# A change to a kernel

A Trainium2 kernel in Tile. Each change is traced through the code before it is run; then its result is given, and at the end why.

## The inputs

From the reference program:

~~~python
D_MODEL = 1024
BATCH = 1
SEQ = 1024
DEPTH = 1
CTX_LEN = 256
GRID_W = 64
ATTN_HEADS = 4
ATTN_HEAD_DIM = 64
ATTN_V_DIM = 2 * ATTN_HEAD_DIM
ATTN_QK_W = ATTN_HEADS * 2 * ATTN_HEAD_DIM
ATTN_V_W = ATTN_HEADS * ATTN_V_DIM
CONV_W = 512
CONV_K = 3
MIX_W = ATTN_V_W + CONV_W
PROJ_W = 2 * ATTN_QK_W + ATTN_V_W + 3 * CONV_W
Q_BLOCK = 128
ROPE_BASE = 10000.0
ROT_AXIS = ATTN_HEAD_DIM // 2
N_EXPERTS = 16
CAP_FACTOR = 2
D_EXPERT = 1024
EPS = 1e-6
kernel_name = "hybrid_diffattn_shortconv_ecmoe_dit"
_drawn_inputs = setup_inputs
def setup_inputs(seed: int = 0) -> dict:
    key = jax.random.key(seed)
    ks = jax.random.split(key, 24)
    f32 = jnp.float32
    nrm = lambda k, shape, s: jax.random.normal(k, shape, f32) * s
    gain = lambda k: 1.0 + 0.05 * jax.random.normal(k, (DEPTH, D_MODEL), f32)
    return {
        "x": nrm(ks[0], (BATCH, SEQ, D_MODEL), 1.0),
        "c": nrm(ks[1], (BATCH, D_MODEL), 1.0),
        "ctx": nrm(ks[2], (BATCH, CTX_LEN, D_MODEL), 1.0),
        "c_ctx": nrm(ks[3], (D_MODEL,), 1.0),
        "w_ada": nrm(ks[4], (DEPTH, D_MODEL, 6 * D_MODEL), 0.5 * D_MODEL ** -0.5),
        "b_ada": nrm(ks[5], (DEPTH, 6 * D_MODEL), 0.01),
        "norm_pre_mix": gain(ks[6]),
        "norm_post_mix": gain(ks[7]),
        "norm_pre_ffn": gain(ks[8]),
        "norm_post_ffn": gain(ks[9]),
        "w_in": nrm(ks[10], (DEPTH, D_MODEL, PROJ_W), D_MODEL ** -0.5),
        "conv_w": nrm(ks[11], (DEPTH, CONV_K, CONV_W), CONV_K ** -0.5),
        "lambda_q1": nrm(ks[12], (DEPTH, ATTN_HEAD_DIM), 0.1),
        "lambda_k1": nrm(ks[13], (DEPTH, ATTN_HEAD_DIM), 0.1),
        "lambda_q2": nrm(ks[14], (DEPTH, ATTN_HEAD_DIM), 0.1),
        "lambda_k2": nrm(ks[15], (DEPTH, ATTN_HEAD_DIM), 0.1),
        "subln_g": 1.0 + 0.05 * jax.random.normal(ks[16], (DEPTH, ATTN_V_DIM), f32),
        "w_out": nrm(ks[17], (DEPTH, MIX_W, D_MODEL), MIX_W ** -0.5),
        "w_router": nrm(ks[18], (DEPTH, D_MODEL, N_EXPERTS), D_MODEL ** -0.5),
        "w_gate": nrm(ks[19], (DEPTH, N_EXPERTS, D_MODEL, D_EXPERT), D_MODEL ** -0.5),
        "w_up": nrm(ks[20], (DEPTH, N_EXPERTS, D_MODEL, D_EXPERT), D_MODEL ** -0.5),
        "w_down": nrm(ks[21], (DEPTH, N_EXPERTS, D_EXPERT, D_MODEL), D_EXPERT ** -0.5),
    }
def setup_inputs(seed=0):
    import zlib
    import numpy as np
    out = dict(_drawn_inputs(seed))
    spreads = {}
    factors = {'norm_post_ffn': 3.813,
     'lambda_q1': 2.726,
     'lambda_q2': 8.0,
     'lambda_k2': 3.059,
     'subln_g': 3.413}
    for name, (base, spread) in spreads.items():
        noise = np.random.default_rng([zlib.crc32(name.encode()), seed]).standard_normal(out[name].shape)
        drawn = base * np.exp(spread * noise) if base else spread * noise
        out[name] = __import__('jax').numpy.asarray(drawn.astype(out[name].dtype))
    for name, factor in factors.items():
        out[name] = (out[name] * factor).astype(out[name].dtype)
    return out
~~~

## The kernel

This version passes the check below. Parts that the changes do not touch are left out, as marked.

~~~python
import math
from collections import deque
from contextlib import ExitStack
import numpy as np
import concourse.bass as bass
import concourse.tile as tile
from concourse import bacc, bass_isa, mybir
from concourse.bass_utils import run_bass_kernel_spmd
F32 = mybir.dt.float32
F32R = mybir.dt.float32r
BF = mybir.dt.bfloat16
I32 = mybir.dt.int32
AF = mybir.ActivationFunctionType
OP = mybir.AluOpType
AX = mybir.AxisListType
PSUM = bass.MemoryType.PSUM
DRAM = bass.MemoryType.DRAM
P = 128
D = 1024
T = 1024
NCTX = 256
NK = T + NCTX
H = 4
E = 16
CAP = 128
KT = 8
EPS = 1e-6
LAM_INIT = 0.8 - 0.6 * math.exp(-0.3 * 0)
SWAP = list(range(16, 32)) + list(range(16))
RAW = 6
KW = 4 * NK
NPA = 22
NPB = 14
NSP = 4
SKEW = 2
# ... lines 36 to 38 left out
FE = (6, 6, 6, 6)
FO = (6, 4, 4, 4)
NFO = 3
def consts():
# ... lines 43 to 51 left out
    cos = np.tile(np.cos(ang).T, (2, 1)).astype(f)
    sin = np.tile((np.sin(ang) * sign).T, (2, 1)).astype(f)
# ... lines 54 to 60 left out
    return {
        "rope": np.ascontiguousarray(np.stack([cos, sin], 1)),
        "ident": np.eye(P, dtype=f),
        "iota": np.tile(np.arange(P, dtype=f), (P, 1)),
# ... lines 65 to 67 left out
def prep(x, c, ctx, c_ctx, w_ada, b_ada, norm_pre_mix, norm_post_mix, norm_pre_ffn,
# ... lines 69 to 71 left out
    A = {}
# ... lines 73 to 78 left out
    A["b2"] = np.tile(a(b_ada)[0, None, :2 * D], (2, 1))
# ... lines 80 to 99 left out
    A.update(consts())
    return {k: np.ascontiguousarray(v) for k, v in A.items()}
def build(tc, nc, I, out, dbg=None):
    V, S, G, PE, SY = nc.vector, nc.scalar, nc.gpsimd, nc.tensor, nc.sync
    dbg = dbg or {}
    EN = mybir.EngineType
    def f(ap):
        return ap.bitcast(F32)
    def split(hi, lo, src):
        S.activation(hi, src, AF.Copy)
        V.tensor_sub(lo, src, f(hi))
    def mm3(ps, wh, wl, mh, ml, first, last):
        PE.matmul(ps, wh, mh, start=first, stop=False)
        PE.matmul(ps, wh, ml, start=False, stop=False)
        PE.matmul(ps, wl, mh, start=False, stop=last)
    es = ExitStack()
    with es:
        es.enter_context(tc.manual_schedule(engines={EN.PE, EN.SP}))
        cp = es.enter_context(tc.tile_pool(name="cp", bufs=1))
        sm = es.enter_context(tc.tile_pool(name="sm", bufs=4))
        dr = es.enter_context(tc.tile_pool(name="dr", bufs=1, space=DRAM))
        pgA = es.enter_context(tc.tile_pool(name="pgA", bufs=NPA))
        psB = es.enter_context(tc.tile_pool(name="psB", bufs=3, space=PSUM))
        def pool(stack, name, bufs=1, **kw):
            return stack.enter_context(tc.tile_pool(name=name, bufs=bufs, reuse_waits="tile", **kw))
        def page(p, name, dt=F32, shape=(P, D)):
            return p.tile(list(shape), dt, name=name, tag="pg")
        def bank(shape, name):
            return psB.tile(list(shape), F32, name=name, tag="b")
        def rsqrt_steps(ss, n, w):
            z = sm.tile([P, 5, w], F32, name=f"nz{w}")
            x, i, y, nh, t = (z[:, k, :] for k in range(5))
            i = i.bitcast(I32)
            V.tensor_scalar(x, ss, 1.0 / n, EPS, op0=OP.mult, op1=OP.add)
            V.tensor_scalar(i, x.bitcast(I32), 1, None, op0=OP.logical_shift_right)
            V.tensor_scalar(y.bitcast(I32), i, -1.0, float(0x5F3759DF), op0=OP.mult, op1=OP.add)
            V.tensor_scalar(nh, x, -0.5, None, op0=OP.mult)
            for _ in range(3):
                yield y
                if w == 1:
                    V.scalar_tensor_tensor(t, y, nh[:, 0:1], y, op0=OP.mult, op1=OP.mult)
                else:
                    V.tensor_mul(t, y, y)
                    V.tensor_mul(t, t, nh)
                V.scalar_tensor_tensor(y, t, 1.5, y, op0=OP.add, op1=OP.mult)
            yield y
        def rsqrt(ss, n, w=1):
            for y in rsqrt_steps(ss, n, w):
                pass
            return y
        qS = [dr.tile([KT, 64, 2, 2, P], F32, name=f"qS{h}") for h in range(H)]
        kS = [dr.tile([P, 2, NK], F32, name=f"kS{h}") for h in range(H)]
        vS = dr.tile([H, P, 2, 10, P], F32, name="vS")
        mS = dr.tile([KT, P, 2, KT, P], F32, name="mS")
        bS = dr.tile([4, 1, D], F32, name="bS")
        xnS = dr.tile([T, D], F32, name="xnS")
        ffS = dr.tile([T, D], F32, name="ffS")
        def const(n, shape, dt=F32, eng=SY):
            t = cp.tile(shape, dt, name=n)
            eng.dma_start(out=t, in_=I[n])
            return t
        cv = const("cv", [P, KT, 2])
        npm = const("npm", [P, KT])
        ident = const("ident", [P, P])
        ones = cp.tile([P, 1], F32, name="ones")
        V.memset(ones, 1.0)
        onesr = cp.tile([P, P], F32R, name="onesr")
        V.tensor_copy(out=onesr, in_=ones.to_broadcast([P, P]))
        onesb = cp.tile([P, P], BF, name="onesb")
        V.memset(onesb, 1.0)
        silu = cp.tile([P, KT, 2], F32, name="silu")
        sg_ = cp.tile([P, KT, 2], F32, name="sgm")
        S.activation(sg_, cv, AF.Exp, scale=-1.0)
        V.tensor_scalar(sg_, sg_, 1.0, None, op0=OP.add)
        V.reciprocal(sg_, sg_)
        V.tensor_mul(silu, cv, sg_)
        aF = cp.tile([P, KT, 2], F32, name="aF")
        shF = cp.tile([P, KT, 2], F32, name="shF")
        xh, xl = [], []
        eP = ExitStack()
        psA = pool(eP, "psA0", 5, space=PSUM)
        def acc(name="acc"):
            return psA.tile([P, 512], F32, name=name, tag="acc")
        e1 = ExitStack()
        xcp = pool(e1, "xcp")
        ch = [xcp.tile([P, NCTX], F32R, name=f"ch{k}") for k in range(KT)]
        cl = [xcp.tile([P, NCTX], F32R, name=f"cl{k}") for k in range(KT)]
        def wblock(cb):
            raw = page(pgA, "wraw", shape=(P, KT, P))
            SY.dma_start(out=raw, in_=I["wF"][cb])
            wh = page(pgA, "wh", F32R, (P, KT, P))
            wl = page(pgA, "wl", F32R, (P, KT, P))
            split(wh, wl, raw)
            return wh, wl
        e0 = ExitStack()
        wap = pool(e0, "wa", 3)
        xp = pool(e0, "xp")
        jp = pool(e0, "jp", 2)
        mrow = jp.tile([2, 2 * D], F32, name="mrow", bufs=1)
        SY.dma_start(out=mrow, in_=I["b2"])
        pm = [acc("pmod") for _ in range(4)]
        for kk in range(KT):
            w = wap.tile([P, 2 * D], F32, name="wa")
            SY.dma_start(out=w, in_=I["wa1"][:, kk, :])
            for q in range(4):
                PE.matmul(pm[q][0:2, :], silu[:, kk, :], w[:, q * 512:q * 512 + 512], start=(kk == 0),
# ... lines 206 to 214 left out
        V.tensor_copy(out=shF, in_=pmT[:, 0])
        V.scalar_tensor_tensor(aF, pmT[:, 1], 1.0, npm[:, :, None].to_broadcast([P, KT, 2]), op0=OP.add, op1=OP.mult)
        for kt in range(KT):
# ... lines 218 to 220 left out
        def load_x(grp):
            w = len(grp)
            ss = sm.tile([P, w], F32, name=f"ssx{w}")
            for j, i in enumerate(grp):
                xt[i] = xp.tile([P, D], F32, name=f"x{i}")
                src = I["x"][i * P:(i + 1) * P, :] if i < 8 else I["ctx"][(i - 8) * P:(i - 7) * P, :]
                SY.dma_start(out=xt[i], in_=src)
                junk = jp.tile([P, D], BF, name="junk")
                S.activation(junk, xt[i], AF.Square, accum_out=ss[:, j:j + 1])
            r = rsqrt(ss, D, w)
            for j, i in enumerate(grp):
                V.tensor_scalar(xt[i], xt[i], r[:, j:j + 1], None, op0=OP.mult)
        def xpose(i0, n, ci, hi, lo, kt):
            ps = bank([P, 512], "pT")
            for j in range(n):
                PE.transpose(out=ps[:, j * P:(j + 1) * P], in_=xt[i0 + j][:, kt * P:(kt + 1) * P], identity=ident)
            w = n * P
            full = jp.tile([P, 512], F32, name="full")
            S.activation(full[:, :w], ps[:, :w], AF.Identity, bias=shF[:, kt, ci:ci + 1], scale=aF[:, kt, ci:ci + 1])
            split(hi, lo, full[:, :w])
        def proj(ps, w, hf):
            sl = slice(hf * 512, hf * 512 + 512)
            for kt in range(KT):
                mm3(ps, w[0][:, kt, :], w[1][:, kt, :], xh[kt][:, sl], xl[kt][:, sl], kt == 0, kt == KT - 1)
# ... lines 245 to 249 left out
        for kt in range(KT):
# ... lines 251 to 253 left out
        for kt in range(4):
            xpose(4, 4, 0, xh[kt][:, 512:1024], xl[kt][:, 512:1024], kt)
        proj(a0[2], wq, 0)
        for kt in range(4, 8):
            xpose(4, 4, 0, xh[kt][:, 512:1024], xl[kt][:, 512:1024], kt)
        proj(a0[1], wk, 1)
        for kt in range(KT):
            xpose(8, 2, 1, ch[kt], cl[kt], kt)
        proj(a0[3], wq, 1)
        for kt in range(KT):
            mm3(a0[4][:, :NCTX], wk[0][:, kt, :], wk[1][:, kt, :], ch[kt], cl[kt], kt == 0, kt == KT - 1)
        e0.close()
        ap = pool(e1, "a1", 2)
        cst = pool(e1, "ropec")
        vp = pool(e1, "wv", 9)
        acp = pool(e1, "acp")
        w5 = wblock(5)
        rope = cst.tile([P, 2, T], F32, name="rope")
        SY.dma_start(out=rope, in_=I["rope"])
        def put(src, hi, lo, scale=None):
            if scale is None:
                split(hi, lo, src)
            else:
                S.activation(hi, src, AF.Copy, scale=scale)
                V.scalar_tensor_tensor(lo, src, scale, f(hi), op0=OP.mult, op1=OP.subtract)
        def rot(ps, c0):
            t1 = ap.tile([P, 512], F32, name="t1")
            t2 = ap.tile([P, 512], F32, name="t2")
            V.tensor_mul(t1, ps, rope[:, 0, c0:c0 + 512])
            V.stream_shuffle(t2, ps, SWAP)
            V.tensor_mul(t2, t2, rope[:, 1, c0:c0 + 512])
            V.tensor_add(t1, t1, t2)
            return t1
        def hilo():
            return ap.tile([P, 512], F32R, name="hi"), ap.tile([P, 512], F32R, name="lo")
        def put_q(h, ps, c0):
            t1 = rot(ps, c0)
            hi, lo = hilo()
            put(t1, hi, lo, 0.125)
            t0 = c0 // P
            for m in range(2):
                a = slice(m * 64, m * 64 + 64)
                for j, x in enumerate((hi, lo)):
                    S.dma_start(out=qS[h][t0:t0 + 4, :, m, j, :].rearrange("t p e -> p t e"),
                                in_=f(x[a, :]).rearrange("p (t e) -> p t e", e=P))
        def put_k(h, src, c0, n):
            hi, lo = hilo()
            put(src, hi[:, :n], lo[:, :n])
            for m in range(2):
                for j, x in enumerate((hi, lo)):
                    S.dma_start(out=kS[h][j * 64:j * 64 + 64, m, c0:c0 + n], in_=f(x[m * 64:m * 64 + 64, :n]))
        for hf in range(2):
            put_k(0, rot(a0[hf], hf * 512), NCTX + hf * 512, 512)
        put_k(0, a0[4][:, :NCTX], 0, NCTX)
        for hf in range(2):
            put_q(0, a0[2 + hf], hf * 512)
        def block(cb, w=None):
            wh, wl = w or wblock(cb)
            h = cb % 4
            for hf in range(2):
                ps = acc()
                c0 = hf * 512
                for kt in range(KT):
                    mm3(ps, wh[:, kt, :], wl[:, kt, :], xh[kt][:, c0:c0 + 512], xl[kt][:, c0:c0 + 512], kt == 0,
                        kt == KT - 1)
                if cb < 4:
                    put_q(h, ps, c0)
                else:
                    put_k(h, rot(ps, c0), NCTX + c0, 512)
            if cb >= 4:
                ps = acc()
                for kt in range(KT):
                    mm3(ps[:, :NCTX], wh[:, kt, :], wl[:, kt, :], ch[kt], cl[kt], kt == 0, kt == KT - 1)
                put_k(h, ps[:, :NCTX], 0, NCTX)
        wvh, wvl = [], []
        for k in range(4):
            raw = vp.tile([P, 2, 512], F32, name="wvraw", tag="wv")
            SY.dma_start(out=raw, in_=I["wV"][:, 2 * k:2 * k + 2, :])
            a = vp.tile([P, 2, 512], F32R, name="wvh", tag="wv")
            b = vp.tile([P, 2, 512], F32R, name="wvl", tag="wv")
            split(a, b, raw)
            wvh += [a[:, 0, :], a[:, 1, :]]
            wvl += [b[:, 0, :], b[:, 1, :]]
# ... lines 337 to 340 left out
        lb = acp.tile([P, 256], F32, name="lb", tag="row")
        la = I["lam"]
        S.dma_start(out=lb, in_=bass.AP(tensor=la.tensor, offset=la.offset, ap=[[0, P], [1, 256]]))
        lp = acp.tile([P, 128], F32, name="lp", tag="w2", bufs=3)
        V.tensor_mul(lp, lb[:, 0:128], lb[:, 128:256])
        ls = cp.tile([P, 2], F32, name="ls")
        V.reduce_sum(ls, lp.rearrange("p (a b) -> p a b", a=2), axis=AX.X)
        S.activation(ls, ls, AF.Exp)
        neglam = cp.tile([P, 1], F32, name="neglam")
        V.tensor_sub(neglam, ls[:, 1:2], ls[:, 0:1])
        V.tensor_scalar(neglam, neglam, LAM_INIT, None, op0=OP.subtract)
        g08 = cp.tile([P, 1], F32, name="g08")
        V.tensor_scalar(g08, late["sg"], 1.0 - LAM_INIT, None, op0=OP.mult)
        for i in range(10):
            ps = acc()
            for kt in range(KT):
                mh, ml, c0 = (ch[kt], cl[kt], i * P) if i < 2 else (xh[kt], xl[kt], (i - 2) * P)
                mm3(ps, mh[:, c0:c0 + P], ml[:, c0:c0 + P], wvh[kt], wvl[kt], kt == 0, kt == KT - 1)
            hi, lo = hilo()
            split(hi, lo, ps)
            for j, t in enumerate((hi, lo)):
                S.dma_start(out=vS[:, :, j, i, :].rearrange("h p e -> p h e"),
                            in_=f(t).rearrange("p (h e) -> p h e", h=H))
        for cb in (1, 6, 2, 7):
            block(cb)
        w3 = wblock(3)
        w12 = wblock(12)
        block(3, w3)
        zero = acp.tile([P, D], F32, name="zero", tag="w2", bufs=3)
        G.memset(zero, 0.0)
        for t in range(KT):
            SY.dma_start(out=ffS[t * P:(t + 1) * P, :], in_=zero)
        e1.close()
        eP.close()
        e3 = ExitStack()
        ep = pool(e3, "ep")
        atp = pool(e3, "atp")
        op_ = pool(e3, "op", 2)
        stk = pool(e3, "stk", 2)
        vhp = pool(e3, "vhp")
        qp_ = pool(e3, "qp", 3)
        cvp = pool(e3, "cvp")
        obp = pool(e3, "obp")
        rwp = pool(e3, "rwp", 3)
        psS = pool(eP, "psS", 1, space=PSUM)
        e3.enter_context(tc.manual_schedule(engines={EN.Activation, EN.DVE, EN.Pool}))
        todo, lazy, sent = deque(), deque(), deque()
        def tick(n=1):
            for _ in range(n):
                if sent:
                    sent.popleft()()
                if todo:
                    todo.popleft()()
                elif lazy:
                    lazy.popleft()()
        def store1(src, blk, t):
            hi = op_.tile([P, 2 * P], F32R, name="shi")
            lo = op_.tile([P, 2 * P], F32R, name="slo")
            split(hi, lo, src)
            sent.append(lambda: [S.dma_start(out=mS[t:t + 2, :, j, blk, :].rearrange("t p e -> p t e"),
                                             in_=f(x).rearrange("p (t e) -> p t e", t=2))
                                 for j, x in enumerate((hi, lo))])
        def store(src, blk, c0):
            for o in range(0, src.shape[-1], 2 * P):
                todo.append(lambda o=o: store1(src[:, o:o + 2 * P], blk, (c0 + o) // P))
        CB = [(12, 16, 8)[kind] + b for b in range(4) for kind in range(3)]
        wraw, wspl, done = {}, {0: w12}, {}
        def wload(i):
            if i < len(CB):
                wraw[i] = page(pgA, "wraw", shape=(P, KT, P))
                SY.dma_start(out=wraw[i], in_=I["wF"][CB[i]])
        def wsplit(i):
            if i < len(CB):
                wspl[i] = page(pgA, "wh", F32R, (P, KT, P)), page(pgA, "wl", F32R, (P, KT, P))
                split(*wspl[i], wraw.pop(i))
                wload(i + 1)
        def conv():
            cw = late["cw"]
            for b in range(4):
                u = cvp.tile([P, T + 2], F32, name="u")
                V.memset(u[:, 0:1], 0.0)
                V.memset(u[:, T + 1:T + 2], 0.0)
                gc = page(pgA, "gc")
                def taps(u=u, gc=gc, b=b):
                    V.tensor_scalar(gc, u[:, 0:T], cw[:, b, 0:1], None, op0=OP.mult)
                def tap(k, u=u, gc=gc, b=b):
                    done[b] = k
                    V.scalar_tensor_tensor(gc, u[:, k:T + k], cw[:, b, k:k + 1], gc, op0=OP.mult, op1=OP.add)
                for kind in range(3):
                    ci = 3 * b + kind
                    while ci not in wspl:
                        tick()
                    wh, wl = wspl.pop(ci)
                    for hf in range(2):
                        c0 = hf * 512
                        sl = slice(c0, c0 + 512)
                        ps = bank([P, 512], "pf")
                        if hf == 0:
                            todo.append(lambda ci=ci: wsplit(ci + 1))
                        for kt in range(KT):
                            first, last = kt == 0, kt == KT - 1
                            PE.matmul(ps, wh[:, kt, :], xh[kt][:, sl], start=first, stop=False)
                            yield
                            PE.matmul(ps, wh[:, kt, :], xl[kt][:, sl], start=False, stop=False)
                            yield
                            PE.matmul(ps, wl[:, kt, :], xh[kt][:, sl], start=False, stop=last)
                            if not last:
                                yield
                        if kind == 0:
                            S.activation(gc[:, sl], ps, AF.Copy)
                        elif kind == 1:
                            V.tensor_mul(u[:, c0 + 1:c0 + 513], ps, gc[:, sl])
                            if hf == 1:
                                todo.append(taps)
                                todo.append(lambda: tap(1))
                                todo.append(lambda: tap(2))
                        else:
                            while done.get(b) != 2:
                                tick()
                            V.tensor_mul(gc[:, sl], ps, gc[:, sl])
                            store(gc[:, sl], 4 + b, c0)
                        yield
        def rows():
            ws = []
            def load(i):
                if i < 4 * KT:
                    ws.append(rwp.tile([P, D], F32, name="wa2", tag="w2"))
                    SY.dma_start(out=ws[i], in_=I["wa2"][i // KT, :, i % KT, :])
            load(0)
            yield
            load(1)
            for v in range(4):
                a = rwp.tile([P, D], F32, name="rowacc", bufs=1)
                G.memset(a, 0.0)
                SY.dma_start(out=a[0:1, :], in_=I["bR"][v])
                for k in range(KT):
                    i = v * KT + k
                    yield
                    if v and k == 0:
                        SY.dma_start(out=bS[v - 1], in_=row[0:1, :])
                    V.scalar_tensor_tensor(a, ws[i], silu[:, k, 0:1], a, op0=OP.mult, op1=OP.add)
                    if k < KT - 1:
                        load(i + 2)
                row = rwp.tile([P, D], F32, name="row", tag="w2")
                G.partition_all_reduce(row, a, P, bass_isa.ReduceOp.add)
                load(v * KT + KT + 1)
            SY.dma_start(out=bS[3], in_=row[0:1, :])
        rowgen = rows()
        woh, wol, worw = [None] * KT, [None] * KT, {}
        st = [dict() for _ in range(KT)]
        def wo_load(kt):
            worw[kt] = page(pgA, "woraw")
            SY.dma_start(out=worw[kt], in_=I["wO"][:, kt, :])
        def wo_split(kt):
            woh[kt], wol[kt] = page(pgA, "woh", F32R), page(pgA, "wol", F32R)
            split(woh[kt], wol[kt], worw.pop(kt))
            if kt + 3 < KT:
                wo_load(kt + 3)
        def load_m(t, p):
            mm = [page(p, "mh", F32R, (P, KT, P)), page(p, "ml", F32R, (P, KT, P))]
            for j in range(2):
                SY.dma_start(out=f(mm[j]), in_=mS[t, :, j])
            st[t]["m"] = mm
        def work():
            yield from conv()
            for kt in range(3):
                wo_load(kt)
            for kt in range(KT):
                lazy.append(lambda kt=kt: wo_split(kt))
            while wol[KT - 1] is None:
                yield "wait"
            load_m(0, pgA)
            for t in range(NFO):
                st[t]["ps"] = page(pgA, "res")
                mh, ml = st[t]["m"]
                for nh in range(2):
                    ps = bank([P, 512], "pf")
                    sl = slice(nh * 512, nh * 512 + 512)
                    for kt in range(KT):
                        first, last = kt == 0, kt == KT - 1
                        PE.matmul(ps, mh[:, kt, :], woh[kt][:, sl], start=first, stop=False)
                        yield
                        PE.matmul(ps, mh[:, kt, :], wol[kt][:, sl], start=False, stop=False)
                        yield
                        PE.matmul(ps, ml[:, kt, :], woh[kt][:, sl], start=False, stop=last)
                        if last:
                            S.activation(st[t]["ps"][:, sl], ps, AF.Copy)
                            if nh:
                                load_m(t + 1, pgA)
                        yield
        filler = work()
        def fill(n):
            for _ in range(n):
                if next(filler, "wait") == "wait":
                    break
        def load_k(h):
            KK = stk.tile([P, 2, NK], F32R, name="KK")
            for m in range(2):
                SY.dma_start(out=f(KK[:, m, :]), in_=kS[h][:, m, :])
            return KK
        def load_q(h, qt):
            q = qp_.tile([P, 2, 2, P], F32R, name="q")
            for r in range(2):
                SY.dma_start(out=f(q[r * 64:r * 64 + 64]), in_=qS[h][qt])
            return q
        def load_v(h):
            vv = vhp.tile([P, 2, 10, P], F32R, name="vv")
            SY.dma_start(out=f(vv), in_=vS[h])
            return vv
        CH = (((0, 512), (512, 512), (1024, 256)), ((0, 256), (256, 512), (768, 512)))
        def scores(q, KK):
            ps = psS.tile([P, 2, NK], F32, name="ps")
            for m in range(2):
                for (k0, n) in CH[m]:
                    for j in range(2):
                        PE.matmul(ps[:, m, k0:k0 + n], q[:, m, j, :], KK[:, m, k0:k0 + n], start=(j == 0),
                                  stop=(j == 1))
            return ps, []
        def maxes(c):
            c[1].extend([ep.tile([P, NK], F32, name="e0", bufs=3), ep.tile([P, P], F32, name="dg", bufs=3),
                     ep.tile([P, NK], F32, name="e1"), sm.tile([P, 2], F32, name="l")])
            for m in range(2):
                c[1].append(sm.tile([P, 1], F32, name=f"nm{m}"))
                V.tensor_reduce(out=c[1][-1], in_=c[0][:, m, :], axis=AX.X, op=OP.max, negate=True)
        def expo(c, m):
            e, l = c[1][2 * m], c[1][3]
            S.activation(e, c[0][:, m, :], AF.Exp, bias=c[1][4 + m], accum_out=l[:, m:m + 1])
        def combine(c):
            e0_, dg, e1_, l = c[1][:4]
            r = sm.tile([P, 2], F32, name="r")
            V.reciprocal(r, l)
            s2 = sm.tile([P, 1], F32, name="s2")
            V.tensor_scalar(s2, r[:, 1:2], l[:, 0:1], neglam[:, 0:1], op0=OP.mult, op1=OP.mult)
            V.tensor_scalar(dg, ident, r[:, 0:1], None, op0=OP.mult)
            S.activation(e1_, e1_, AF.Copy, scale=s2[:, 0:1])
            G.tensor_add(e0_, e0_, e1_)
        at = {}
        GRP = ((0, 4), (4, 4), (8, 2))
        def transp(c, qt, g):
            par = qt % 2
            k0, n = GRP[g]
            if par == 0:
                at[g] = (atp.tile([P, n, 2 * P], F32R, name=f"ath{g}"), atp.tile([P, n, 2 * P], F32R, name=f"atl{g}"))
            hi, lo = at[g]
            ps = bank([P, 4, P], "ptr")
            for j in range(n):
                PE.matmul(ps[:, j, :], c[1][0][:, (k0 + j) * P:(k0 + j + 1) * P], c[1][1], start=True, stop=True)
            sl = slice(par * P, par * P + P)
            return hi[:, :, sl], lo[:, :, sl], ps[:, :n, :]
        def hi(x):
            S.activation(x[0], x[2], AF.Copy)
        def lo(x):
            V.tensor_sub(x[1], x[2], f(x[0]))
        ob = {}
        def av(vv, h, qp):
            po = bank([P, 2 * P], "po")
            for g, (k0, n) in enumerate(GRP):
                hi, lo = at[g]
                for j in range(n):
                    k = k0 + j
                    mm3(po, vv[:, 0, k, :], vv[:, 1, k, :], hi[:, j, :], lo[:, j, :], k == 0, k == 9)
            single = h == H - 1
            if qp == 0 or single:
                tick(len(todo))
                ob["o"] = obp.tile([P, 2 * P], F32, name="o2", bufs=2) if single else obp.tile([P, T], F32, name="o")
                ob["ss"] = sm.tile([P, KT], F32, name="ss8")
                ob["q0"] = qp
            o, ss, q0 = ob["o"], ob["ss"], ob["q0"]
            c = 2 * (qp - q0)
            sl = slice(c * P, (c + 2) * P)
            sq = op_.tile([P, 2 * P], F32, name="sq")
            S.activation(o[:, sl], po, AF.Copy)
            S.activation(sq, po, AF.Square)
            last = qp == 3 or single
            w = c + 2
            nt = {}
            def norm1():
                px = bank([P, 2], "px")
                for j in range(2):
                    PE.matmul(px[:, j:j + 1], sq[:, j * P:j * P + P], ones[:, 0:1], start=True, stop=True)
                V.tensor_copy(out=ss[:, c:c + 2], in_=px)
                nt["g"] = rsqrt_steps(ss[:, 0:w], P, w)
            def newton():
                nt["r"] = next(nt["g"])
            def norm2(c0):
                n = min(4, w - c0)
                pr = bank([P, 4 * P], "pr")
                for j in range(n):
                    PE.transpose(out=pr[:, j * P:j * P + P],
                                 in_=nt["r"][:, c0 + j:c0 + j + 1].to_broadcast([P, P]), identity=ident)
                s_ = slice(c0 * P, (c0 + n) * P)
                V.scalar_tensor_tensor(o[:, s_], o[:, s_], g08[:, 0:1], pr[:, :n * P], op0=OP.mult, op1=OP.mult)
                store(o[:, s_], h, (2 * q0 + c0) * P)
            return [norm1] + ([newton] * 4 + [lambda c0=c0: norm2(c0) for c0 in range(0, w, 4)] if last else [])
        seq = [(h, qt) for h in range(H) for qt in range(8)]
        N = len(seq)
        KK = {0: load_k(0)}
        qq = [load_q(*seq[i]) for i in range(3)]
        VV = {0: load_v(0)}
        fill(F00)
        wload(1)
        next(rowgen)
        cs = []
        for i in range(2):
            cs.append(scores(qq[i], KK[0]))
            maxes(cs[i])
            expo(cs[i], 0)
            expo(cs[i], 1)
            fill(F0)
            combine(cs[i])
            tick()
            next(rowgen)
            next(rowgen)
            fill(F1 * i)
        steps = []
        def step():
            if steps:
                steps.pop(0)()
        for i, (h, qt) in enumerate(seq):
            j = i + 2
            odd = qt % 2
            FI = FO if odd else FE
            c = None
            if j < N:
                c = scores(qq[j], KK[seq[j][0]])
                cs.append(c)
            x0 = transp(cs[i], qt, 0)
            x1 = transp(cs[i], qt, 1)
            if c:
                maxes(c)
            hi(x0)
            hi(x1)
            if j + 1 < N:
                qq.append(load_q(*seq[j + 1]))
            if qt == 4 and h + 1 < H:
                KK[h + 1] = load_k(h + 1)
            if c:
                expo(c, 0)
            lo(x0)
            lo(x1)
            fill(FI[0])
            x2 = transp(cs[i], qt, 2)
            hi(x2)
            lo(x2)
            if c:
                expo(c, 1)
            next(rowgen, None)
            step()
            if odd:
                new = av(VV[h], h, qt // 2)
                if qt == 7 and h + 1 < H:
                    VV[h + 1] = load_v(h + 1)
            step()
            fill(FI[1])
            step()
            if c:
                combine(c)
            tick()
            fill(FI[2])
            step()
            if lazy or len(todo) > 3:
                tick()
            step()
            fill(FI[3])
            step()
            step()
            tick()
            if odd:
                steps = new
            cs[i] = None
        while steps:
            fill(6)
            step()
        tick(len(todo) + len(lazy) + 1)
        tick()
        for _ in rowgen:
            pass
        for _ in filler:
            pass
        e3.close()
        eP.close()
        rp = pool(es, "rp")
        hp = pool(es, "hp", 9)
        e4 = ExitStack()
        pgB = pool(e4, "pgB", NPB)
        psO = pool(e4, "psO", 2, space=PSUM)
        bc = {}
        NROW = {"G1": 0, "A2": 1, "G2": 2}
        for v, n in enumerate(("G1", "S2", "A2", "G2")):
            bc[n] = page(hp if n == "G2" else pgB, "bc" + n)
            src = bS[v]
            SY.dma_start(out=bc[n], in_=bass.AP(tensor=src.tensor, offset=src.offset, ap=[[0, P], [1, D]]))
            if n in NROW:
                nb = page(pgA, "nb")
                src = I["nrow"][NROW[n]]
                SY.dma_start(out=nb, in_=bass.AP(tensor=src.tensor, offset=src.offset, ap=[[0, P], [1, D]]))
                V.scalar_tensor_tensor(bc[n], bc[n], 1.0 if n == "A2" else 0.0, nb, op0=OP.add, op1=OP.mult)
        hT = [None] * KT
        aff = rp.tile([P, KT, E], F32, name="aff")
        affT = page(pgB, "affT", shape=(E, T))
        def load_x2(t):
            xr = page(hp, "xr")
            SY.dma_start(out=xr, in_=I["x"][t * P:(t + 1) * P, :])
            st[t]["x"] = xr
        def oproj(t, nh):
            if nh == 0:
                st[t]["ps"] = psO.tile([P, D], F32, name="po4")
            ps = st[t]["ps"]
            mh, ml = st[t]["m"]
            sl = slice(nh * 512, nh * 512 + 512)
            for kt in range(KT):
                mm3(ps[:, sl], mh[:, kt, :], ml[:, kt, :], woh[kt][:, sl], wol[kt][:, sl], kt == 0, kt == KT - 1)
        def post(t):
            ts = slice(t * P, t * P + P)
            ps = st[t]["ps"]
            m = page(pgB, "m4")
            ss = sm.tile([P, 1], F32, name="ss")
# ... lines 758 to 762 left out
            ss = sm.tile([P, 1], F32, name="ss")
# ... lines 764 to 772 left out
        def xtr(t):
            xT = page(pgB, "xT4", shape=(P, KT, P))
            for g in range(2):
                pp = bank([P, 4, P], "pt4")
                for j in range(4):
                    PE.transpose(out=pp[:, j, :], in_=st[t]["xn"][:, (4 * g + j) * P:(4 * g + j + 1) * P],
                                 identity=ident)
                S.activation(xT[:, 4 * g:4 * g + 4, :], pp, AF.Copy)
            st[t]["xT"] = xT
        def router(t):
            pl = bank([P, E], "pl")
            for kt in range(KT):
                PE.matmul(pl, st[t]["xT"][:, kt, :], late["wr"][:, kt, :], start=(kt == 0), stop=(kt == KT - 1))
            nm = sm.tile([P, 1], F32, name="rmx")
            V.tensor_reduce(out=nm, in_=pl, axis=AX.X, op=OP.max, negate=True)
            sx = sm.tile([P, 1], F32, name="rsx")
            ex = sm.tile([P, E], F32, name="rex")
            S.activation(ex, pl, AF.Exp, bias=nm[:, 0:1], accum_out=sx)
            V.reciprocal(sx, sx)
            V.tensor_scalar(aff[:, t, :], ex, sx[:, 0:1], None, op0=OP.mult)
        def afft(t):
            pq = bank([E, P], "pq")
            PE.transpose(out=pq, in_=aff[:, t, :], identity=ident)
            V.tensor_copy(out=affT[:, t * P:(t + 1) * P], in_=pq)
# ... lines 797 to 801 left out
        xq, rq, aq = deque(range(NFO)), deque(), deque()
        def step():
            if aq:
                afft(aq.popleft())
            if rq:
                aq.append(rq.popleft())
                router(aq[-1])
            if xq:
                rq.append(xq.popleft())
                xtr(rq[-1])
# ... lines 812 to 827 left out
        thr = rp.tile([P, E], F32, name="thr")
        pos = rp.tile([P, KT, E], F32, name="pos")
        tokb = rp.tile([P, KT, E, 5], BF, name="tokb")
        e5 = e4
        kp = pool(e5, "kp")
        m8 = kp.tile([E, 8], F32, name="m8")
# ... lines 834 to 839 left out
        V.tensor_copy(out=thr, in_=pth)
        thb = thr[:, None, :].to_broadcast([P, KT, E])
        ge = kp.tile([P, KT, 2, E], BF, name="ge")
        V.tensor_tensor(out=ge[:, :, 0, :], in0=aff, in1=thb, op=OP.is_gt)
        V.tensor_tensor(out=ge[:, :, 1, :], in0=aff, in1=thb, op=OP.is_equal)
# ... lines 845 to 854 left out
        ng = kp.tile([P, E], F32, name="ng")
        V.tensor_copy(out=ng, in_=pn)
        pc = kp.tile([P, KT, 2, E], F32, name="pc")
        V.tensor_copy(out=pc, in_=pp.rearrange("p k (a e) -> p k a e", a=2))
        BIG = 4096.0
        V.tensor_add(pc[:, :, 1, :], pc[:, :, 1, :], ng[:, None, :].to_broadcast([P, KT, E]))
        V.tensor_scalar(pc, pc, BIG, None, op0=OP.subtract)
        V.tensor_mul(pc, pc, ge)
        V.tensor_add(pos, pc[:, :, 0, :], pc[:, :, 1, :])
        V.tensor_scalar(pos, pos, BIG, None, op0=OP.add)
        V.tensor_copy(out=tokb[:, :, :, 0:2], in_=late["tok"][:, :, None, :].to_broadcast([P, KT, E, 2]))
        rest = kp.tile([P, KT, E], F32, name="rest")
        V.tensor_copy(out=tokb[:, :, :, 2], in_=aff)
        V.tensor_sub(rest, aff, tokb[:, :, :, 2])
        V.tensor_copy(out=tokb[:, :, :, 3], in_=rest)
        V.tensor_sub(rest, rest, tokb[:, :, :, 3])
        V.tensor_copy(out=tokb[:, :, :, 4], in_=rest)
# ... lines 872 to 876 left out
        def eacc(name):
            return psE.tile([P, 512], F32, name=name, tag="acc")
        def route(e):
            oh = x1.tile([P, KT, P], BF, name="oh")
# ... lines 881 to 885 left out
            s = sm.tile([P, 5], F32, name="slot")
            V.tensor_copy(out=s, in_=pi)
            idx = sm.tile([P, 1], I32, name="idx")
            V.tensor_add(idx, s[:, 0:1], s[:, 1:2])
            g = sm.tile([P, 1], F32, name="g")
            V.tensor_add(g, s[:, 2:3], s[:, 3:4])
            V.tensor_add(g, g, s[:, 4:5])
            xs = x1.tile([P, D], F32, name="xs")
            G.indirect_dma_start(out=xs, out_offset=None, in_=xnS[:, :],
                                 in_offset=bass.IndirectOffsetOnAxis(ap=idx[:, :1], axis=0))
            return idx, g, xs, s
        def tsplit(src, k0, hi, lo):
            pp = bank([P, 4, P], "ptt")
            for j in range(4):
                PE.transpose(out=pp[:, j, :], in_=src[:, j * P:(j + 1) * P], identity=ident)
            split(hi[:, k0:k0 + 4, :], lo[:, k0:k0 + 4, :], pp)
        def chunk(e, c):
            r = []
            for q in range(4):
                raw = page(pgA, "raw", shape=(P, 2, 512))
                SY.dma_start(out=raw, in_=I["we"][e, c, :, 2 * q:2 * q + 2, :])
                hi = spl.tile([P, 2, 512], F32R, name="whi")
                lo = spl.tile([P, 2, 512], F32R, name="wlo")
                split(hi, lo, raw)
                r.append((hi, lo))
            return r
        def prod(ps, xh_, xl_, w):
            for kt in range(KT):
                hi, lo = w[kt // 2]
                mm3(ps, xh_[:, kt, :], xl_[:, kt, :], hi[:, kt % 2, :], lo[:, kt % 2, :], kt == 0, kt == KT - 1)
        def xsplit(xs):
            hi, lo = x1.tile([P, KT, P], F32R, name="xsh"), x1.tile([P, KT, P], F32R, name="xsl")
            for k in range(2):
                tsplit(xs[:, k * 512:k * 512 + 512], 4 * k, hi, lo)
            return hi, lo
        def glu(hg, hu):
            a = x1.tile([P, 512], F32, name="act", bufs=2)
            S.activation(a, hg, AF.Silu)
            V.tensor_mul(a, a, hu)
            return a
        cur = route(0)
        xh_, xl_ = xsplit(cur[2])
        for e in range(E):
            idx, g = cur[:2]
            ach, acl = x1.tile([P, KT, P], F32R, name="ach"), x1.tile([P, KT, P], F32R, name="acl")
# ... lines 931 to 953 left out
            if e + 1 < E:
                y = x1.tile([P, D], F32, name="y")
# ... lines 956 to 968 left out
        V.tensor_copy(out=identr, in_=ident)
# ... lines 970 to 976 left out
        tt = sm.tile([P, KT], F32, name="tt")
# ... lines 978 to 983 left out
        for t in range(KT):
            ps = psF.tile([P, D], F32, name="pff")
# ... lines 986 to 992 left out
            ss = sm.tile([P, 1], F32, name="ss")
# ... lines 994 to 999 left out
def kernel(**inputs):
    A = prep(**inputs)
    nc = bacc.Bacc("TRN2", target_bir_lowering=False, num_devices=1)
    I = {k: nc.dram_tensor("in_" + k, v.shape, mybir.dt.from_np(v.dtype), kind="ExternalInput").ap()
         for k, v in A.items()}
    out = nc.dram_tensor("out_y", (T, D), F32, kind="ExternalOutput").ap()
    with tile.TileContext(nc) as tc:
        build(tc, nc, I, out)
    r = run_bass_kernel_spmd(nc, [{"in_" + k: v for k, v in A.items()}], core_ids=[0])
    return r.results[0]["out_y"].reshape(1, T, D)
~~~

## The check

Each version is built for the chip and then run in the instruction-level simulator with its race detector on. The run must end, and the outputs must be finite and agree with the reference within bounds. A version can fail by a data race, a semaphore race, a deadlock, NaN or inf, wrong values, a read of memory that it has not written, or a refusal by the build. The simulator fills memory that was never written with NaN and refuses most reads of bytes that still belong to an earlier tile. Tile gives a tile its slot at its first write; tiles of one tag take their slots in the order in which the code first writes them, while other ready work may be reordered; a deadlock over slots is found when the kernel is built. The race detector takes semaphore waits and drains, with what follows from them, as order. Queue order serves between TensorE's matmuls and transposes, except in the row-tile case below; on another engine it does not order a compute instruction's write after an earlier compute instruction's read, whatever the distance. It also counts as data races, when nothing orders them, two engines on one PSUM bank and 32-partition quadrant, reads included; two matmuls from different row tiles of one tiling mode into one bank and quadrant; and two Pool instructions in which different Q7 cores both read or both write the same 16 partitions, the cores being counted from each operand's start partition. A wait on an engine's compute instruction covers its earlier compute instructions. Most reads of SBUF or PSUM bytes last written under another tensor's name are refused, padding included.

## Change 1, to the kernel above

~~~diff
--- before.py
+++ after.py
@@ -381,7 +381,7 @@
         qp_ = pool(e3, "qp", 3)
         cvp = pool(e3, "cvp")
         obp = pool(e3, "obp")
-        rwp = pool(e3, "rwp", 3)
+        rwp = pool(e3, "rwp", 2)
         psS = pool(eP, "psS", 1, space=PSUM)
         e3.enter_context(tc.manual_schedule(engines={EN.Activation, EN.DVE, EN.Pool}))
         todo, lazy, sent = deque(), deque(), deque()
@@ -394,8 +394,8 @@
                 elif lazy:
                     lazy.popleft()()
         def store1(src, blk, t):
-            hi = op_.tile([P, 2 * P], F32R, name="shi")
-            lo = op_.tile([P, 2 * P], F32R, name="slo")
+            hi = op_.tile([P, 2 * P], F32R, name="shi", bufs=4)
+            lo = op_.tile([P, 2 * P], F32R, name="slo", bufs=4)
             split(hi, lo, src)
             sent.append(lambda: [S.dma_start(out=mS[t:t + 2, :, j, blk, :].rearrange("t p e -> p t e"),
                                              in_=f(x).rearrange("p (t e) -> p t e", t=2))
@@ -467,8 +467,6 @@
                     ws.append(rwp.tile([P, D], F32, name="wa2", tag="w2"))
                     SY.dma_start(out=ws[i], in_=I["wa2"][i // KT, :, i % KT, :])
             load(0)
-            yield
-            load(1)
             for v in range(4):
                 a = rwp.tile([P, D], F32, name="rowacc", bufs=1)
                 G.memset(a, 0.0)
@@ -480,10 +478,10 @@
                         SY.dma_start(out=bS[v - 1], in_=row[0:1, :])
                     V.scalar_tensor_tensor(a, ws[i], silu[:, k, 0:1], a, op0=OP.mult, op1=OP.add)
                     if k < KT - 1:
-                        load(i + 2)
+                        load(i + 1)
                 row = rwp.tile([P, D], F32, name="row", tag="w2")
                 G.partition_all_reduce(row, a, P, bass_isa.ReduceOp.add)
-                load(v * KT + KT + 1)
+                load(v * KT + KT)
             SY.dma_start(out=bS[3], in_=row[0:1, :])
         rowgen = rows()
         woh, wol, worw = [None] * KT, [None] * KT, {}
@@ -690,7 +688,6 @@
                 new = av(VV[h], h, qt // 2)
                 if qt == 7 and h + 1 < H:
                     VV[h + 1] = load_v(h + 1)
-            step()
             fill(FI[1])
             step()
             if c:
@@ -700,9 +697,7 @@
             step()
             if lazy or len(todo) > 3:
                 tick()
-            step()
             fill(FI[3])
-            step()
             step()
             tick()
             if odd:
~~~

### Trace

1. The hunks in order.
 - `rwp = pool(e3, "rwp", 2)`: tag `w2` (tiles `wa2` and `row`, 4 KiB per partition each) goes from 3 slots to 2. `rowacc` has its own `bufs=1`.
 - `store1`: tags `shi` and `slo` ([P, 256] fp32r, 1 KiB each) go from 2 slots to 4.
 - `rows()`: the first `yield` and `load(1)` are removed.
 - `load(i + 2)` becomes `load(i + 1)`, and `load(v * KT + KT + 1)` becomes `load(v * KT + KT)`. The prefetch distance drops from 2 to 1.
 - Main loop: the `step()` after the `av` branch is removed.
 - Main loop: the `step()` before `fill(FI[3])` and one of the two after it are removed. Seven `step()` calls per iteration become four.

2. Space. `rwp` loses one slot of 1024 × 4 = 4096 bytes. `op_` gains 2 slots × 2 tags × 1024 = 4096 bytes. The net change is 0 bytes, so no space fault arises from this change.

3. Does the two-slot `w2` ring lock up? Trip v=0: `load(0)` takes slot 0. At k=0 the multiply reads `ws[0]`, then `load(1)` takes slot 1. At k=1 it reads `ws[1]`, then `load(2)` wants slot 0, whose only reader has already been emitted. At k=7 `ws[7]` (slot 1) is read and nothing is loaded. `row` takes slot 0 from `ws[6]`, already read. `load(8)` takes slot 1 from `ws[7]`, already read.
 Trip v=1, k=0: `SY.dma_start(out=bS[v - 1], in_=row[0:1, :])` is emitted, `ws[8]` is read, then `load(9)` wants slot 0 from `row`, whose reader is emitted earlier on SP. In trip v=3, `load(32)` is stopped by `if i < 4 * KT`, and `bS[3]` is written after the loop. Every release precedes, in emission order, the write that needs it.

4. Are the indices of `ws` right? For v=0 the loads are 0, then 1 to 7, then 8. For v=1, k=0 to 6 loads 9 to 15, then 16. Each `ws[i]` is appended exactly once and before its read, so `ws[i]` always exists. The generator now has 32 yields, and the calls are 1 + 4 + 32 = 37, with `next(rowgen, None)` in the main loop. The five bare `next(rowgen)` calls come long before exhaustion. This closes.

5. `a` now gets its memset one `next` earlier, in the first call. `G.memset(a, 0.0)` is followed by the `bR` DMA into row 0, and the multiply comes after the yield. The writes precede the reads under the same tile name, and Tile supplies the waits between engines. Closed.

6. `shi`/`slo` with four slots. `tick` sends one entry of `sent` before running one `todo`, and `store1` adds one entry, so at most one pair is unsent at any time. Two slots already sufficed for that, and four only loosen it. No fault.

7. The step count. After the change one iteration has these calls: one after `next(rowgen, None)` (before `av`), one after `fill(FI[1])`, one after `fill(FI[2])`, and one after `fill(FI[3])`. `steps = new` stands at the end of an odd iteration. Could it overwrite unfinished steps? From one assignment to the next there are 4 (even) + 4 (odd) = 8 calls. The longest list is `[norm1] + [newton] * 4` plus `norm2(0)` and `norm2(4)` (w=8), which is 7. Nothing is dropped, so finite values from a lost normalization are ruled out.

8. The order relative to the next `av` is a separate question: which steps have run when `av` is called? The list of head 0, qp 3 is installed at the end of (h=0, qt=7). Then (h=1, qt=0) performs 4: `norm1` and three `newton`. (h=1, qt=1) performs one more before `av`: the fourth `newton`. Five are done, and `norm2(0)` and `norm2(4)` remain. Before the change the count was 7 + 1 = 8 ≥ 7, so both had run.

9. What does `av(VV[1], 1, 0)` do at that point? With qp == 0 it runs `tick(len(todo))`, which flushes only stores already queued. The stores of head 0 are queued inside `norm2`, so they are not there. It then makes `ob["o"] = ... obp.tile([P, T], F32, name="o")`. `obp = pool(e3, "obp")` has `bufs=1`, and head 1 is not `single`, so this is the same tag and the same sole slot as head 0's `o`. The first write to it is `S.activation(o[:, sl], po, AF.Copy)`, emitted in this `av`.

10. Who still uses head 0's `o`? The closure of `norm2` holds the old local `o`. After this `av`, the `step()` following `fill(FI[1])` runs `norm2(0)`: `V.scalar_tensor_tensor(o[:, s_], o[:, s_], g08[:, 0:1], pr[:, :n * P], ...)`. The one after `fill(FI[2])` runs `norm2(4)`. Each calls `store(o[:, s_], h, ...)`, whose later `store1` runs `split(hi, lo, src)`, with `S.activation(hi, src, AF.Copy)` reading the old `o`.

11. Could the scheduler move the late readers forward? `e3.enter_context(tc.manual_schedule(engines={EN.Activation, EN.DVE, EN.Pool}))` covers this region, and PE and SP are manual from the start, so each engine keeps the written order. On Activation the copy into the new `o` comes first and waits for the slot. The slot is freed only after all accessors of the old `o`, among them the `S.activation` of `store1`, later on the same in-order queue. With the written order kept on Activation by `manual_schedule`, the later read cannot pass the waiting copy. That is a cycle on Activation alone, independent of timing.

12. Other places. Head 3 uses `o2` with `bufs=2` and lists of 6. At the next `av` five are done and `norm2(0)` is late, but the other slot is free. By the `av` after that, its step has run and `tick(len(todo))` flushes its stores. So head 3 closes. Head 2 to head 3 changes tag from `o` to `o2`, with no reuse. Heads 0 to 1 and 1 to 2 both hit the fault of steps 8 to 11.

13. Weighing. The row ring, the indices, the space and the store buffers hold. The removed `step()` calls leave `norm2` of head 0 behind the first write of head 1's `o` in a one-slot tag, under a fixed engine order. The old tile cannot be released before the new one is written, and the new one cannot be written before the release. This is certain on every schedule, and a deadlock over slots is expected to be found at the build, before any value is computed.

Verdict before the run: it deadlocks (chance of passing: 3 in 100).

### Result

The version deadlocked.

~~~text
DeadlockException: Deadlock detected!
Tile o_3021 (needed by I-3024, InstActivation from kernel.py::610) is waiting for a slot of tag 'o' (without tag= or offset=, a tile's tag is its name) of pool 'obp' (bufs=1); all of that tag's slots are held by o_2137.
Tile pr_3059 (needed by I-3060, InstMatmult from kernel.py::627) is waiting for a slot of tag 'b' of pool 'psB' (bufs=3); all of that tag's slots are held by pf_2904, pf_3056, po_2984.
If the tiles on a line above must be live at the same time, raise bufs= for their tag or give some of them another tag.
  line 1001, in kernel: with tile.TileContext(nc) as tc:
~~~

## Trying a fix

Steps 8 to 11 found it: o_3021 at I-3024 waits for tag 'o' of 'obp' (bufs=1), held by o_2137. The pr_3059 line, with po_2984 among the holders of tag 'b', follows from it. One repair is to run every remaining step before `av`.

~~~diff
--- before.py
+++ after.py
@@ -686,4 +686,6 @@
             step()
             if odd:
+                while steps:
+                    step()
                 new = av(VV[h], h, qt // 2)
                 if qt == 7 and h + 1 < H:
~~~

At (1,1) and (2,1) five steps are done; the drain runs `norm2(0)` and `norm2(4)`, and `tick(len(todo))` then emits the four stores before the copy into the new `o`. No space is added. The `pr` banks have their readers emitted before `po` opens, even beside an open `pf`. Head 3's stores come later than in the passing version, so an early `load_m` is the remaining, small risk. Chance of passing: 91 in 100.

The patched version produced NaN or inf.

~~~text
NonfiniteError: mS_80 has 16384 nan elements, 12.5%
~~~

### A second try, on top of the first

The deadlock is gone; the first patch fell short by draining too late. 16384 NaN at 12.5% means 131072 elements, one `mS[t, :, j]` as `load_m` reads it, with one of its 8 blocks unwritten, likely head 3's. DRAM reads see only stores emitted earlier. A head 3 list has 6 entries. The passing version ran its `norm2` as call 6 of an even iteration, before the closing `tick()`. With 4 calls that `norm2` fell to the next odd iteration's `av`, so `store1` and its `sent` entry came later, while `filler` kept its pace towards `load_m`. Which `t` depends on the left-out F00, F0 and F1. A repair can finish the list after `fill(FI[3])` in the even iteration; that also clears the old `o` before `av`, so the first drain goes.

~~~diff
--- before.py
+++ after.py
@@ -686,6 +686,4 @@
             step()
             if odd:
-                while steps:
-                    step()
                 new = av(VV[h], h, qt // 2)
                 if qt == 7 and h + 1 < H:
@@ -701,5 +699,6 @@
                 tick()
             fill(FI[3])
-            step()
+            while steps:
+                step()
             tick()
             if odd:
~~~

Three steps run before `fill(FI[3])`; the loop after it runs at most 4 more, making 7. Both `norm2` calls then stand between that fill and the closing `tick()`, as in the passing version, so stores, ticks, lazy splits and `load_m` keep its order. Only `newton` steps move, and they take no bank. Lists are empty before each `av`. What remains is a fault in the two-slot `w2` ring, which steps 3 and 4 recount as sound. Chance of passing: 94 in 100.

The patched version passed the check.

The run confirms that finishing each list before the closing `tick()` removes the lock and the NaN; it does not show which `t` had lacked a block, and the patched version was not run on a chip. That head 3's block was the missing one follows from the printed queues: `tick()` runs a lazy split only when `todo` is empty, so the conv blocks are sent before `load_m(0)`, and a missing block of head 2 would have left head 3's missing as well, which makes 25%. The second try's sentence that `filler` kept its pace is wrong. After `conv()` the store DMA of a head 3 list goes out at the same `tick()` of the odd iteration, after `combine`, in the passing version and with the first patch. What moved is the even iteration's closing `tick()`: with no store in `todo` it ran a `wo_split` instead, and `work()` waits for the last `wo_split` before it emits `load_m(0)`. That this brought the load in front of the store is inferred, since the exact place of `load_m` rests on the left-out F00, F0 and F1. The patch cures the fault. It gives up the spreading of the last entries over later iterations: up to four now run in one place. The other hunks were not tested alone.

## Why change 1 failed

The message shows the wait: a first write waits until the sole slot of its tag is released. The code shows the rest: under `manual_schedule` a reader of the old tile, the `S.activation` in the `split` of `store1`, stands behind that write on Activation. Before the change, seven `step()` calls in the even iteration emptied the longest list before the next `av`, whose `tick(len(todo))` then emitted the last readers.

The second run brought out another rule. A DRAM tile is read as the stores emitted up to that point have left it; Tile orders a load after earlier stores, but cannot make it wait for a store that the code emits later. `load_m` is emitted at the pace of `filler`, which first waits for the `wo_split` calls that `tick()` runs, and the stores at the pace of `step()` and `tick()`. No line makes `load_m` wait for the store of head 3. The seven calls had put `norm2` before the closing `tick()`, so that with `todo` otherwise empty this `tick()` ran `store1` and not a `wo_split`. A drain just before `av` satisfies the slot rule alone; a drain before the closing `tick()` satisfies both.

On a chip. The build stops while the instructions are being ordered, so no program exists and nothing reaches a chip.

The trace in hindsight. Step 8 decided the case, and steps 9 to 11 carry it to the one-slot tag `o`. The message also shows a wait over tag `b` of `psB`, which the trace did not name; step 11's cycle is enough without it.

Step 12 closes head 3 for slots only. It did not ask whether head 3's stores still precede `load_m` once the ticks do other work, and the run of the first try showed that such a question was open. Its claim that heads 1 to 2 would also lock was not reached, since the build stopped. Steps 2 to 6 treat hunks that the patched version keeps, and it passed.

To carry over. When deferred steps are thinned out, count how many run before the next first write that has to reuse a slot, and check that no reader of the tile that holds the slot stands behind that write on a fixed-order engine, directly or through another wait. Then check that the stores which those steps queue are still emitted before the loads that read them, also where a freed `tick()` brings the loads forward.
